# A change to a kernel

A Trainium2 kernel in Tile. Each change is traced through the code before it is run; then its result is given, and at the end why.

## The reference

~~~python
import math
import jax, jax.numpy as jnp
from jax import lax
import numpy as np
D_MODEL = 1024
BATCH = 1
SEQ = 1024
DEPTH = 1
PLE_DIM = 256
MIX_WIDTH = D_MODEL
ATTN_WIDTH = MIX_WIDTH // 2
SGU_WIDTH = MIX_WIDTH - ATTN_WIDTH
HEAD_DIM = 64
N_ATTN_HEADS = ATTN_WIDTH // HEAD_DIM
N_SGU_GROUPS = 4
SGU_GROUP_DIM = SGU_WIDTH // N_SGU_GROUPS
SGU_CHUNK = 128
DILATION_PAIRS = ((128, 1), (512, 4), (2048, 16))
QBLK = 128
D_FF = ((8 * D_MODEL + 3 * 256 - 1) // (3 * 256)) * 256
PROJ_COLS = 3 * ATTN_WIDTH + 2 * SGU_WIDTH
EPS = 1e-6
NEG = -1e30
kernel_name = "hybrid_dilated_attn_gmlp_block"
def rmsnorm(x, g):
    xf = x.astype(jnp.float32)
    y = xf * lax.rsqrt(jnp.mean(xf * xf, axis=-1, keepdims=True) + EPS)
    return (y * g.astype(jnp.float32)).astype(x.dtype)
def layernorm(x, g, b):
    xf = x.astype(jnp.float32)
    mu = jnp.mean(xf, axis=-1, keepdims=True)
    xc = xf - mu
    y = xc * lax.rsqrt(jnp.mean(xc * xc, axis=-1, keepdims=True) + EPS)
    return (y * g.astype(jnp.float32) + b.astype(jnp.float32)).astype(x.dtype)
def dilated_branch(q, k, v, slopes, window, dilation):
    B, H, S, hd = q.shape
    span = dilation * QBLK
    s_pad = -(-S // span) * span
    M = s_pad // dilation
    nb = M // QBLK
    n_steps = window // dilation
    pad = ((0, 0), (0, 0), (0, s_pad - S), (0, 0))
    def to_blocks(t):
        t = jnp.pad(t, pad).reshape(B, H, M, dilation, hd).transpose(0, 1, 3, 2, 4)
        return t.reshape(B, H, dilation, nb, QBLK, hd)
    def with_prev(t):
        prev = jnp.pad(t, ((0, 0), (0, 0), (0, 0), (1, 0), (0, 0), (0, 0)))[:, :, :, :-1]
        return jnp.concatenate([prev, t], axis=-2)
    qb = to_blocks(q)
    kc = with_prev(to_blocks(k))
    vc = with_prev(to_blocks(v))
    s = jnp.einsum('bhrnqc,bhrnkc->bhrnqk', qb, kc)
    qi = jnp.arange(QBLK)[:, None]
    ki = jnp.arange(2 * QBLK)[None, :]
    steps = QBLK + qi - ki
    blk = jnp.arange(nb)[:, None, None]
    valid = (steps >= 0) & (steps <= n_steps) & (blk * QBLK - QBLK + ki >= 0)
    dist = (jnp.clip(steps, 0, None) * dilation).astype(jnp.float32)
    bias = -slopes[:, None, None] * dist[None]
    s = s + bias[None, :, None, None]
    s = jnp.where(valid[None, None, None], s, NEG)
    mx = jnp.max(s, axis=-1, keepdims=True)
    e = jnp.exp(s - mx)
    den = jnp.sum(e, axis=-1)
    o = jnp.einsum('bhrnqk,bhrnkc->bhrnqc', e, vc) / den[..., None]
    lse = mx[..., 0] + jnp.log(den)
    o = o.reshape(B, H, dilation, M, hd).transpose(0, 1, 3, 2, 4).reshape(B, H, s_pad, hd)[:, :, :S]
    lse = lse.reshape(B, H, dilation, M).transpose(0, 1, 3, 2).reshape(B, H, s_pad)[:, :, :S]
    return o, lse
def dilated_attention(q, k, v):
    B, S, _ = q.shape
    dtype = q.dtype
    def heads(t):
        return t.reshape(B, S, N_ATTN_HEADS, HEAD_DIM).transpose(0, 2, 1, 3).astype(jnp.float32)
    qh = heads(q) * (HEAD_DIM ** -0.5)
    kh, vh = heads(k), heads(v)
    slopes = 2.0 ** (-8.0 * (jnp.arange(N_ATTN_HEADS, dtype=jnp.float32) + 1.0) / N_ATTN_HEADS)
    outs, lses = [], []
    for window, dilation in DILATION_PAIRS:
        o, l = dilated_branch(qh, kh, vh, slopes, window, dilation)
        outs.append(o)
        lses.append(l)
    w = jax.nn.softmax(jnp.stack(lses, axis=0), axis=0)
    out = jnp.sum(w[..., None] * jnp.stack(outs, axis=0), axis=0)
    return out.transpose(0, 2, 1, 3).reshape(B, S, ATTN_WIDTH).astype(dtype)
def spatial_gating(u, z, ln_g, ln_b, w_s, b_s):
    B, S, _ = u.shape
    nc = S // SGU_CHUNK
    u = jax.nn.gelu(u).reshape(B, S, N_SGU_GROUPS, SGU_GROUP_DIM)
    z = jax.nn.gelu(z).reshape(B, S, N_SGU_GROUPS, SGU_GROUP_DIM)
    z = layernorm(z, ln_g, ln_b)
    zc = z.reshape(B, nc, SGU_CHUNK, N_SGU_GROUPS, SGU_GROUP_DIM)
    causal = jnp.tril(jnp.ones((SGU_CHUNK, SGU_CHUNK), dtype=w_s.dtype))
    wm = w_s * causal[None]
    mixed = jnp.einsum('gij,bnjgc->bnigc', wm, zc) + b_s.T[None, None, :, :, None]
    out = u * mixed.reshape(B, S, N_SGU_GROUPS, SGU_GROUP_DIM)
    return out.reshape(B, S, SGU_WIDTH)
def setup_inputs(seed: int = 0) -> dict:
    key = jax.random.key(seed)
    ks = jax.random.split(key, 20)
    f32 = jnp.float32
    def nrm(k, shape, scale):
        return jax.random.normal(k, shape, f32) * scale
    def gain(k, shape):
        return 1.0 + 0.05 * jax.random.normal(k, shape, f32)
    L = DEPTH
    return {
        "x": jax.random.normal(ks[0], (BATCH, SEQ, D_MODEL), f32),
        "p": jax.random.normal(ks[1], (DEPTH, BATCH, SEQ, PLE_DIM), f32),
        "ln_pre_mix": gain(ks[2], (L, D_MODEL)),
        "w_in": nrm(ks[3], (L, D_MODEL, PROJ_COLS), D_MODEL ** -0.5),
        "sgu_ln_g": gain(ks[4], (L, SGU_GROUP_DIM)),
        "sgu_ln_b": nrm(ks[5], (L, SGU_GROUP_DIM), 0.02),
        "w_spatial": nrm(ks[6], (L, N_SGU_GROUPS, SGU_CHUNK, SGU_CHUNK), SGU_CHUNK ** -0.5),
        "b_spatial": gain(ks[7], (L, N_SGU_GROUPS, SGU_CHUNK)),
        "attn_out_norm": gain(ks[8], (L, ATTN_WIDTH)),
        "sgu_out_norm": gain(ks[9], (L, SGU_WIDTH)),
        "w_out": nrm(ks[10], (L, MIX_WIDTH, D_MODEL), MIX_WIDTH ** -0.5),
        "ln_post_mix": gain(ks[11], (L, D_MODEL)),
        "ln_pre_ffn": gain(ks[12], (L, D_MODEL)),
        "w_gate_up": nrm(ks[13], (L, D_MODEL, 2 * D_FF), D_MODEL ** -0.5),
        "w_down": nrm(ks[14], (L, D_FF, D_MODEL), D_FF ** -0.5),
        "ln_post_ffn": gain(ks[15], (L, D_MODEL)),
        "w_pe_gate": nrm(ks[16], (L, D_MODEL, D_MODEL), D_MODEL ** -0.5),
        "b_pe_gate": nrm(ks[17], (L, D_MODEL), 0.02),
        "w_pe_proj": nrm(ks[18], (L, PLE_DIM, D_MODEL), PLE_DIM ** -0.5),
    }
def reference(x, p, ln_pre_mix, w_in, sgu_ln_g, sgu_ln_b, w_spatial, b_spatial,
              attn_out_norm, sgu_out_norm, w_out, ln_post_mix, ln_pre_ffn, w_gate_up,
              w_down, ln_post_ffn, w_pe_gate, b_pe_gate, w_pe_proj):
    h = x
    splits = [ATTN_WIDTH, 2 * ATTN_WIDTH, 3 * ATTN_WIDTH, 3 * ATTN_WIDTH + SGU_WIDTH]
    for i in range(DEPTH):
        a = rmsnorm(h, ln_pre_mix[i])
        proj = a @ w_in[i]
        q, k, v, u, z = jnp.split(proj, splits, axis=-1)
        attn = dilated_attention(q, k, v)
        sgu = spatial_gating(u, z, sgu_ln_g[i], sgu_ln_b[i], w_spatial[i], b_spatial[i])
        groups = jnp.concatenate([rmsnorm(attn, attn_out_norm[i]),
                                  rmsnorm(sgu, sgu_out_norm[i])], axis=-1)
        mixed = groups @ w_out[i]
        h = h + rmsnorm(mixed, ln_post_mix[i])
        f = rmsnorm(h, ln_pre_ffn[i])
        g, up = jnp.split(f @ w_gate_up[i], 2, axis=-1)
        y = (jax.nn.silu(g) * up) @ w_down[i]
        h = h + rmsnorm(y, ln_post_ffn[i])
        gate = jax.nn.sigmoid(h @ w_pe_gate[i] + b_pe_gate[i])
        h = h + gate * (p[i] @ w_pe_proj[i])
    return h
_drawn_inputs = setup_inputs
def setup_inputs(seed=0):
    import zlib
    import numpy as np
    out = dict(_drawn_inputs(seed))
    spreads = {}
    factors = {'sgu_ln_g': 15.116, 'sgu_ln_b': 30.38, 'b_pe_gate': 29.152, 'b_spatial': 4.555}
    for name, (base, spread) in spreads.items():
        noise = np.random.default_rng([zlib.crc32(name.encode()), seed]).standard_normal(out[name].shape)
        drawn = base * np.exp(spread * noise) if base else spread * noise
        out[name] = __import__('jax').numpy.asarray(drawn.astype(out[name].dtype))
    for name, factor in factors.items():
        out[name] = (out[name] * factor).astype(out[name].dtype)
    return out
~~~

## The kernel

This version passes the check below.

~~~python
import heapq
from contextlib import ExitStack
import numpy as np
import concourse.bass as bass
import concourse.tile as tile
from concourse import mybir
from concourse._compat import with_exitstack
F32 = mybir.dt.float32
F32R = mybir.dt.float32r
AF = mybir.ActivationFunctionType
ALU = mybir.AluOpType
PSUM = bass.MemoryType.PSUM
P = 128
S = 1024
D = 1024
NT = S // P
KT = D // P
H = 8
HD = 64
AW = 512
FF = 2816
PLE = 256
EPS = 1e-6
NEG = -1e30
DILATIONS = ((128, 1), (512, 4), (2048, 16))
class Weave:
    def __init__(self):
        self.now, self.seq, self.heap = 0.0, 0, []
    def add(self, us):
        self.now += us
    def go(self, gen, after=0.0):
        self.seq += 1
        heapq.heappush(self.heap, (self.now + after, self.seq, gen))
    def pump(self):
        while self.heap and self.heap[0][0] <= self.now:
            _, _, gen = heapq.heappop(self.heap)
            wait = next(gen, None)
            if wait is not None:
                self.go(gen, wait)
    def tick(self, us):
        self.now += us
        self.pump()
    def need(self, ready):
        while not ready():
            self.now = max(self.now, self.heap[0][0])
            self.pump()
@with_exitstack
def hybrid_block(ctx: ExitStack, tc, a, out):
    nc = tc.nc
    mid = ctx.enter_context(tc.tile_pool(name="mid", bufs=50))
    sml = ctx.enter_context(tc.tile_pool(name="sml", bufs=9))
    cst = ctx.enter_context(tc.tile_pool(name="cst", bufs=1))
    tiny = ctx.enter_context(tc.tile_pool(name="tiny", bufs=16))
    psp = ctx.enter_context(tc.tile_pool(name="psp", bufs=8, space=PSUM))
    uid = [0]
    def nm(s):
        uid[0] += 1
        return f"{s}_{uid[0]}"
    def M(dt=F32, shape=(P, 1024)):
        return mid.tile(list(shape), dt, tag="m", name=nm("m"))
    def SM(dt=F32, shape=(P, 512)):
        return sml.tile(list(shape), dt, tag="s", name=nm("s"))
    def PB(shape=(P, 512)):
        return psp.tile(list(shape), F32, tag="p", name=nm("p"))
    def T1(n=1):
        return tiny.tile([P, 8], F32, tag="t", name=nm("t"))[:, :n]
    W = Weave()
    def f32(ap):
        return ap.bitcast(F32)
    def split_lo(lo, x, hi):
        nc.vector.tensor_tensor(out=lo, in0=x, in1=f32(hi), op=ALU.subtract)
    def rows(w, k0, nk, c0, ncol):
        return w[k0 * P : (k0 + nk) * P, c0 : c0 + ncol].rearrange("(k p) n -> p k n", p=P)
    w_in, w_out, w_gu, w_dn = (a[n][0] for n in ("w_in", "w_out", "w_gate_up", "w_down"))
    w_pg, w_pp = a["w_pe_gate"][0], a["w_pe_proj"][0]
    def piece_a(w, c0, kk):
        return (512, [rows(w, 4 * kk + 2 * i, 2, c0, 512) for i in range(2)])
    def piece_2(w, c0, c1):
        return (256, [[rows(w, 4 * i, 4, c, P) for c in (c0, c1)] for i in range(2)])
    def piece_r(w, k0):
        return (1024, [rows(w, k0 + i, 1, 0, 1024) for i in range(2)])
    def load_raw(piece):
        n, parts = piece
        raws = []
        for part in parts:
            raw = M()
            rv = raw.rearrange("p (k n) -> p k n", n=n)
            if isinstance(part, list):
                for i, src in enumerate(part):
                    nc.sync.dma_start(rv[:, :, i * P : (i + 1) * P], src)
            else:
                nc.sync.dma_start(rv, part)
            raws.append(raw)
        return raws
    yd = tc.dram_tile([FF, S], F32, name="yd")
    NG = FF // P // 2
    pieces = []
    for c0 in (1024, 2048, 1536):
        pieces += [piece_a(w_in, c0, kk) for kk in range(2)]
    pieces += [piece_2(w_in, p * P, AW + p * P) for p in range(4)]
    pieces += [piece_a(w_out, nh * 512, kk) for kk in (1, 0) for nh in range(2)]
    for g in range(NG):
        pieces += [piece_r(yd, 2 * g), piece_r(w_dn, 2 * g)]
    pieces.append(piece_r(w_pp, 0))
    pieces += [piece_a(w_pg, nh * 512, kk) for nh in range(2) for kk in range(2)]
    class Stream:
        def __init__(self):
            self.loaded, self.taken, self.ready = 0, 0, {}
        def load(self, delay=8.0):
            i = self.loaded
            self.loaded += 1
            W.go(self.split(i, load_raw(pieces[i]), pieces[i][0]), delay)
        def split(self, i, raws, n):
            got = []
            for raw in raws:
                hi, lo = M(F32R), M(F32R)
                for c in range(2):
                    cs = slice(512 * c, 512 * (c + 1))
                    nc.scalar.copy(hi[:, cs], raw[:, cs])
                    split_lo(lo[:, cs], raw[:, cs], hi[:, cs])
                    if c == 0 or raw is not raws[-1]:
                        yield 1.0
                got += [(hi[:, c : c + n], lo[:, c : c + n]) for c in range(0, 1024, n)]
            self.ready[i] = got
        def ahead(self, n, delay=8.0):
            while self.loaded < min(len(pieces), self.taken + n):
                self.load(delay)
        def take(self, n=1, look=1):
            self.ahead(n + look)
            got = []
            for _ in range(n):
                W.need(lambda: self.taken in self.ready)
                got.append(self.ready.pop(self.taken))
                self.taken += 1
            return got if n > 1 else got[0]
    stream = Stream()
    ident = cst.tile([P, P], F32, name="ident")
    fold = cst.tile([P, HD], F32, name="fold")
    mhalf = cst.tile([P, 8], F32, name="mhalf")
    nc.vector.memset(mhalf, -0.5)
    def bcast(tile_ap, src):
        nc.sync.dma_start(tile_ap, src.partition_broadcast(P))
    def rstd_from(ssq, n, count):
        r = T1(n)
        nc.gpsimd.tensor_scalar(
            out=r, in0=ssq, scalar1=1.0 / count, scalar2=EPS, op0=ALU.mult, op1=ALU.add
        )
        r2 = T1(n)
        nc.gpsimd.tensor_tensor(out=r2, in0=r, in1=mhalf[:, :n], op=ALU.pow)
        return r2
    def sumsq(x, junk):
        acc = T1()
        nc.scalar.activation(junk, x, AF.Square, accum_out=acc)
        return acc
    def norm_apply(dst, x, rstd, g):
        nc.vector.scalar_tensor_tensor(
            out=dst, in0=x, scalar=rstd, in1=g, op0=ALU.mult, op1=ALU.mult
        )
    def transpose_split(src, dst):
        for kk in range(src.shape[1] // 512):
            ps = PB((P, 4, P))
            for j in range(4):
                c = (4 * kk + j) * P
                nc.tensor.transpose(ps[:, j, :], src[:, c : c + P], ident)
            W.add(0.43)
            hi, lo = dst(kk)
            nc.scalar.copy(hi, ps)
            split_lo(lo, ps, hi)
    def mm3(ps, l, r, first, last):
        nc.tensor.matmul(ps, l[0], r[0], start=first, stop=False)
        nc.tensor.matmul(ps, l[0], r[1], start=False, stop=False)
        nc.tensor.matmul(ps, l[1], r[0], start=False, stop=last)
    def gemm(ps, terms):
        for i, (l, r) in enumerate(terms):
            mm3(ps, l, r, i == 0, i == len(terms) - 1)
            W.add(0.648)
            if i % 4 == 3 and i < len(terms) - 1:
                W.pump()
    class Feat:
        def __init__(self):
            self.t, self.done = {}, set()
        def tile(self, half, kp):
            if (half, kp) not in self.t:
                self.t[half, kp] = tuple(M(F32R, (P, 2, 512)) for _ in range(2))
            return self.t[half, kp]
        def fill(self, t, src):
            c = slice((t % 4) * P, (t % 4 + 1) * P)
            for kp in range(4):
                if kp % 2 == 0:
                    ps = PB((P, 4, P))
                    for j in range(4):
                        nc.tensor.transpose(ps[:, j, :], src[:, (2 * kp + j) * P : (2 * kp + j + 1) * P], ident)
                    W.add(0.43)
                v = ps[:, 2 * (kp % 2) : 2 * (kp % 2) + 2, :]
                hi, lo = self.tile(t // 4, kp)
                nc.scalar.copy(hi[:, :, c], v)
                split_lo(lo[:, :, c], v, hi[:, :, c])
            self.done.add(t)
        def need(self, *ts):
            W.need(lambda: all(t in self.done for t in ts))
        def tok(self, t, k):
            c = (t % 4) * P
            return tuple(x[:, k % 2, c : c + P] for x in self.tile(t // 4, k // 2))
        def wide(self, half, k):
            return tuple(x[:, k % 2, :] for x in self.tile(half, k // 2))
    def tok_terms(feat, t, wp):
        return [(feat.tok(t, k), wp[k // 4][k % 4]) for k in range(KT)]
    def feat_terms(feat, half, wp, c):
        return [(tuple(w[:, c] for w in wp[k]), feat.wide(half, k)) for k in range(KT)]
    x = a["x"][0]
    aT = Feat()
    g_pre = M()
    xts = {}
    def x_load(t):
        xts[t] = M()
        nc.sync.dma_start(xts[t], x[t * P : (t + 1) * P, :])
    def x_chain(t):
        xt = xts.pop(t)
        xn = M()
        rstd = rstd_from(sumsq(xt, xn), 1, D)
        norm_apply(xn, xt, rstd, g_pre)
        yield 3.0
        aT.fill(t, xn)
    ones = SM()[:1, :P]
    nc.vector.memset(ones, 1.0)
    g_raw = M()[:1, :]
    nc.sync.dma_start(g_raw, a["ln_pre_mix"])
    x_load(0)
    nc.sync.dma_start(ident, a["c_ident"])
    x_load(1)
    stream.load(4.0)
    x_load(2)
    x_load(3)
    stream.load(9.0)
    x_load(4)
    x_load(5)
    for c in range(2):
        ps = PB()
        nc.tensor.matmul(ps, ones, g_raw[:, c * 512 : (c + 1) * 512], start=True, stop=True)
        nc.scalar.copy(g_pre[:, c * 512 : (c + 1) * 512], ps)
    for t in range(4):
        W.go(x_chain(t), (0.0, 1.0, 3.0, 5.0)[t])
    lng = cst.tile([P, P], F32, name="lng")
    lnb = cst.tile([P, P], F32, name="lnb")
    bsp = cst.tile([P, 4], F32, name="bsp")
    wsp = SM(F32, (P, 4, P))
    wmT = cst.tile([P, 4, P], F32, name="wmT")
    brow = SM()[:4, :P]
    causal = SM()[:, :P]
    nc.sync.dma_start(causal, a["c_causal"])
    nc.sync.dma_start(fold, a["c_fold"])
    bcast(lng, a["sgu_ln_g"][0])
    bcast(lnb, a["sgu_ln_b"][0])
    nc.sync.dma_start(brow, a["b_spatial"][0])
    nc.sync.dma_start(wsp, a["w_spatial"][0].rearrange("g i j -> i g j"))
    def spatial_weights():
        ps = PB((P, 4, P))
        for g in range(4):
            nc.tensor.transpose(ps[:, g, :], wsp[:, g, :], ident)
        nc.vector.tensor_tensor(
            out=wmT, in0=ps, in1=causal.unsqueeze(1).to_broadcast([P, 4, P]), op=ALU.mult
        )
        pb = PB()[:, :4]
        nc.tensor.transpose(pb, brow, ident[:4, :4])
        nc.vector.tensor_copy(bsp, pb)
        W.add(0.5)
        return
        yield
    W.go(spatial_weights(), 20.0)
    vd = tc.dram_tile([S, AW], F32, name="vd")
    sgud = tc.dram_tile([S, AW], F32, name="sgud")
    stream.taken = 2
    for group in range(2):
        banks = [PB() for _ in range(4)]
        for kk in range(2):
            W.need(lambda: kk in stream.ready)
            wv = stream.ready[kk]
            for i in range(4):
                t = 4 * group + i
                aT.need(t)
                for k in range(4):
                    mm3(banks[i], aT.tok(t, 4 * kk + k), wv[k], kk + k == 0, 4 * kk + k == KT - 1)
                W.add(2.6)
                if group == 0 and kk == 0:
                    W.go(x_chain(t + 4), 8.0)
                    if t < 2:
                        x_load(t + 6)
                    else:
                        stream.load(8.0 + t)
                if group == 1 and kk == 0 and i > 1:
                    stream.load()
                if kk == 1:
                    v = SM()
                    nc.scalar.copy(v, banks[i])
                    nc.sync.dma_start(vd[t * P : (t + 1) * P, :], v)
                W.pump()
    del stream.ready[0], stream.ready[1]
    def z_chain(t, z):
        st = T1(8), T1(8), T1(8), T1(8)
        mv = T1(8).rearrange("p (g c) -> p g c", c=2)
        for g in range(4):
            nc.vector.bn_stats(st[g][:, :6], z[:, g, :])
        for g in range(4):
            nc.vector.bn_aggr(mv[:, g, :], st[g][:, :6])
        rs = rstd_from(mv[:, :, 1], 4, 1.0)
        yield 2.0
        for g in range(4):
            nc.vector.tensor_scalar(
                out=z[:, g, :], in0=z[:, g, :], scalar1=mv[:, g, 0:1], scalar2=rs[:, g : g + 1],
                op0=ALU.subtract, op1=ALU.mult,
            )
        nc.vector.tensor_tensor(out=z, in0=z, in1=lng.unsqueeze(1).to_broadcast([P, 4, P]), op=ALU.mult)
        nc.vector.tensor_tensor(out=z, in0=z, in1=lnb.unsqueeze(1).to_broadcast([P, 4, P]), op=ALU.add)
    def mix_chain(t, z, u):
        ps = PB((P, 4, P))
        for g in range(4):
            nc.tensor.matmul(ps[:, g, :], wmT[:, g, :], z[:, g, :], start=True, stop=True)
        W.add(0.9)
        for g in range(4):
            ug = u[:, g * P : (g + 1) * P]
            nc.vector.scalar_tensor_tensor(
                out=ug, in0=ps[:, g, :], scalar=bsp[:, g : g + 1], in1=ug, op0=ALU.add, op1=ALU.mult
            )
        nc.sync.dma_start(sgud[t * P : (t + 1) * P, :], u)
        return
        yield
    wz = stream.take(2, 2)
    wu = stream.take(2, 1)
    for t in range(NT):
        z = SM(F32, (P, 4, P))
        ps = PB()
        gemm(ps, tok_terms(aT, t, wz))
        nc.scalar.activation(z.rearrange("p g c -> p (g c)"), ps, AF.Gelu_apprx_tanh)
        W.go(z_chain(t, z), 0.5)
        ps = PB()
        u = SM()
        gemm(ps, tok_terms(aT, t, wu))
        nc.scalar.activation(u, ps, AF.Gelu_apprx_tanh)
        W.go(mix_chain(t, z, u), 3.0)
        W.pump()
    qk = {}
    def project_qk(pr):
        wp = stream.take(1, 1 if pr < 3 else 2)
        hl = [(M(F32R), M(F32R)) for _ in range(2)]
        for half in range(2):
            cs = slice(half * 512, (half + 1) * 512)
            for n in range(2):
                hi, lo = hl[n]
                ps = PB()
                gemm(ps, feat_terms(aT, half, wp, slice(n * P, (n + 1) * P)))
                sc = HD**-0.5 if n == 0 else 1.0
                nc.scalar.mul(hi[:, cs], ps, sc)
                nc.vector.scalar_tensor_tensor(
                    out=lo[:, cs], in0=ps, scalar=sc, in1=f32(hi[:, cs]),
                    op0=ALU.mult, op1=ALU.subtract,
                )
                W.pump()
        qk[pr] = hl
    att = [M(F32, (P, 2, AW)) for _ in range(4)]
    den = cst.tile([P, H, NT], F32, name="den")
    rden = cst.tile([P, H, NT], F32, name="rden")
    nc.vector.memset(den, 0.0)
    units_left = {t: 4 for t in range(4)}
    after_block = {}
    pairs_out = {}
    def unit(pr, hh, Pq, vhl, bias):
        h = 2 * pr + hh
        (qh, ql), (kh, kl) = qk[pr]
        r = slice(hh * HD, (hh + 1) * HD)
        es = []
        for i in (2 * Pq, 2 * Pq + 1):
            n = P * (i + 1)
            e = M()
            qs = slice(i * P, (i + 1) * P)
            prev = None
            for c0 in range(0, n, 512):
                c1 = min(n, c0 + 512)
                ps = PB()[:, : c1 - c0]
                nc.tensor.matmul(ps, qh[r, qs], kh[r, c0:c1], start=True, stop=False)
                nc.tensor.matmul(ps, qh[r, qs], kl[r, c0:c1], start=False, stop=False)
                nc.tensor.matmul(ps, ql[r, qs], kh[r, c0:c1], start=False, stop=True)
                W.add(3 * max(0.1, 0.216 * (c1 - c0) / 512))
                m = T1()
                o = (7 - i) * P
                nc.vector.tensor_tensor_reduce(
                    out=e[:, c0:c1], in0=ps, in1=bias[:, o + c0 : o + c1], scale=-1.0,
                    scalar=3.0e38 if prev is None else prev, op0=ALU.add, op1=ALU.min, accum_out=m,
                )
                prev = m
            nc.scalar.activation(
                e[:, :n], e[:, :n], AF.Exp, bias=prev, scale=-1.0, accum_out=den[:, h, i : i + 1]
            )
            es.append(e)
            yield 0.3
        yield 3.0
        nj = 2 * Pq + 2
        po = PB()[:, :256]
        todo = []
        def av():
            b, eh, el = todo.pop(0)
            for jj in range(2):
                j = 2 * b + jj
                lone = j == nj - 1
                for s, ee in ((0, eh), (1, el)):
                    nc.tensor.matmul(
                        po[:, P:] if lone else po, vhl[:, j, :],
                        ee[:, jj, :P] if lone else ee[:, jj, :],
                        start=(j == 0 and s == 0), stop=(lone and s == 1),
                    )
                    W.add(0.107)
        for b in range(nj // 2):
            ps = PB((P, 2, 256))
            for jj in range(2):
                j = 2 * b + jj
                lone = j == nj - 1
                for ii in range(1 if lone else 0, 2):
                    c = (ii if not lone else 0) * P
                    nc.tensor.transpose(ps[:, jj, c : c + P], es[ii][:, j * P : (j + 1) * P], ident)
            W.add(0.4)
            w = 512 if b < nj // 2 - 1 else 384
            fl = lambda z: z.rearrange("p a b -> p (a b)")[:, :w]
            eh, el = SM(F32R, (P, 2, 256)), SM(F32R, (P, 2, 256))
            nc.scalar.copy(fl(eh), fl(ps))
            split_lo(fl(el), fl(ps), fl(eh))
            todo.append((b, eh, el))
            yield 0.8
            if len(todo) > 1:
                av()
        yield 1.0
        av()
        oT = M()[:, :256]
        nc.scalar.copy(oT, po)
        yield 1.0
        if (pr, Pq) not in pairs_out:
            pairs_out[pr, Pq] = PB((P, 2, 2, HD))
        pt = pairs_out[pr, Pq]
        for ii in range(2):
            nc.tensor.matmul(pt[:, ii, hh, :], oT[:, ii * P : (ii + 1) * P], fold, start=True, stop=True)
        W.add(0.3)
        t0 = 2 * Pq
        nc.vector.reciprocal(rden[:, h, t0 : t0 + 2], den[:, h, t0 : t0 + 2])
        dst = att[Pq][:, :, h * HD : (h + 1) * HD]
        nc.vector.tensor_tensor(
            out=dst, in0=pt[:, :, hh, :],
            in1=rden[:, h, t0 : t0 + 2].unsqueeze(2).to_broadcast([P, 2, HD]), op=ALU.mult,
        )
        done_units.add((pr, hh, Pq))
        if h == H - 1:
            after_block[Pq]()
    done_units = set()
    def attention(ratio):
        for pr in range(4):
            while pr not in qk:
                yield 1.0
            v = M(F32, (P, 8, P))
            nc.sync.dma_start(
                v, vd[:, pr * P : (pr + 1) * P].rearrange("(j p) c -> p j c", p=P)
            )
            biases, vhls = [], []
            for hh in range(2):
                b = M()
                nc.sync.dma_start(b, a["c_bias"][2 * pr + hh])
                biases.append(b)
            yield 5.0
            for hh in range(2):
                vhl = M(F32R, (P, 8, P))
                src = v[:, :, hh * HD : (hh + 1) * HD]
                nc.scalar.copy(vhl[:, :, 0:HD], src)
                split_lo(vhl[:, :, HD:], src, vhl[:, :, 0:HD])
                vhls.append(vhl)
            for Pq in range(4):
                for hh in range(2):
                    W.go(unit(pr, hh, Pq, vhls[hh], biases[hh]))
                    yield ratio * (0.9 + 1.35 * Pq)
    project_qk(0)
    W.go(attention(1.8))
    for pr in range(1, 4):
        project_qk(pr)
    g_out, g_post, g_ffn = M(), M(), M()
    bcast(g_out[:, :AW], a["attn_out_norm"][0])
    bcast(g_out[:, AW:], a["sgu_out_norm"][0])
    h1d = tc.dram_tile([S, D], F32, name="h1d")
    gs, ga = {}, {}
    def group_chain(t, v, c, dst):
        xn = SM()
        rstd = rstd_from(sumsq(v, xn), 1, AW)
        norm_apply(xn, v, rstd, g_out[:, c])
        yield 3.0
        hl = M(F32R, (P, 2, 4, P))
        transpose_split(xn, lambda kk: (hl[:, 0], hl[:, 1]))
        dst[t] = hl
    def sgu_chain(t):
        u = SM()
        nc.sync.dma_start(u, sgud[t * P : (t + 1) * P, :])
        yield 4.0
        yield from group_chain(t, u, slice(AW, D), gs)
    def half_terms(hl, wp):
        return [((hl[:, 0, k], hl[:, 1, k]), wp[k]) for k in range(4)]
    def attn_done(Pq):
        def run():
            for tt in range(2):
                W.go(group_chain(2 * Pq + tt, att[Pq][:, tt, :], slice(0, AW), ga), 0.5 + tt)
        return run
    for Pq in range(4):
        after_block[Pq] = attn_done(Pq)
    W.go(sgu_chain(0))
    W.go(sgu_chain(1))
    part = [M() for _ in range(NT)]
    ws = stream.take(2, 1)
    for t in range(NT):
        W.need(lambda: t in gs)
        if t + 2 < NT:
            W.go(sgu_chain(t + 2))
        hl = gs.pop(t)
        for nh in range(2):
            ps = PB()
            gemm(ps, half_terms(hl, ws[nh]))
            nc.scalar.copy(part[t][:, nh * 512 : (nh + 1) * 512], ps)
            W.pump()
    bcast(g_post, a["ln_post_mix"][0])
    bcast(g_ffn, a["ln_pre_ffn"][0])
    F = {}
    f_done = set()
    def F_tile(q, kp):
        if (q, kp) not in F:
            F[q, kp] = tuple(M(F32R, (P, 2, 512)) for _ in range(2))
        return F[q, kp]
    def F_fill(q, t, src):
        c = slice(t * P, (t + 1) * P)
        ps = PB((P, 4, P))
        for j in range(4):
            nc.tensor.transpose(ps[:, j, :], src[:, j * P : (j + 1) * P], ident)
        W.add(0.43)
        for i in range(2):
            hi, lo = F_tile(q, i)
            v = ps[:, 2 * i : 2 * i + 2, :]
            nc.scalar.copy(hi[:, :, c], v)
            split_lo(lo[:, :, c], v, hi[:, :, c])
    def token_sum(x, y, op=ALU.add):
        r = SM()
        nc.gpsimd.tensor_tensor(out=r, in0=x, in1=y, op=op)
        return r
    LO, HI = slice(0, 512), slice(512, 1024)
    def h_chain(t, xt):
        m = part[t]
        f = M()
        rstd = rstd_from(sumsq(m, f), 1, D)
        norm_apply(m, m, rstd, g_post)
        nc.vector.tensor_tensor(out=m, in0=m, in1=xt, op=ALU.add)
        nc.sync.dma_start(h1d[t * P : (t + 1) * P, :], m)
        yield 5.0
        rstd = rstd_from(sumsq(m, f), 1, D)
        norm_apply(m, m, rstd, g_ffn)
        if t < 4:
            s5 = token_sum(m[:, LO], m[:, HI])
            yield 5.0
            F_fill(3, t, m[:, LO])
            yield 0.5
            F_fill(5, t, s5)
        else:
            f0 = part[t - 4]
            s2 = token_sum(m[:, LO], m[:, HI])
            s1 = token_sum(f0[:, LO], m[:, HI])
            yield 5.0
            F_fill(4, t - 4, m[:, HI])
            yield 0.5
            F_fill(2, t - 4, s2)
            s6 = token_sum(m[:, LO], f0[:, LO], ALU.subtract)
            yield 0.5
            F_fill(1, t - 4, s1)
            s7 = token_sum(f0[:, HI], m[:, HI], ALU.subtract)
            yield 0.5
            F_fill(6, t - 4, s6)
            yield 0.5
            F_fill(7, t - 4, s7)
        f_done.add(t)
    NN = FF // P
    EARLY = 3
    ORDER = (3, 5, 4, 2, 1, 6, 7)
    t_order = [(n, q) for n in range(EARLY) for q in (3, 5)]
    t_order += [(n, q) for n in range(EARLY) for q in ORDER[2:]]
    t_order += [(n, q) for n in range(EARLY, NN) for q in ORDER]
    t_ready, t_raw, t_used = {}, {}, [0]
    def t_load(n):
        if n < NN and n not in t_raw:
            t_raw[n] = load_raw(piece_2(w_gu, n * P, FF + n * P))
    def t_chain(limit):
        for i, (n, q) in enumerate(t_order):
            while i - t_used[0] >= limit[0]:
                yield 0.5
            if n not in t_raw:
                t_load(n)
                yield 8.0
            if q == 4 and n >= EARLY - 1 or (n, q) == (0, 3):
                t_load(n + 1)
            blk = [[r.rearrange("p (k n) -> p k n", n=2 * P)[:, :, m * P : (m + 1) * P] for m in range(2)] for r in t_raw[n]]
            (w11, w12), (w21, w22) = blk
            x = {2: w11, 5: w22}.get(q)
            if x is None:
                y, z, op = {
                    1: (w11, w22, ALU.add), 3: (w12, w22, ALU.subtract), 4: (w21, w11, ALU.subtract),
                    6: (w11, w12, ALU.add), 7: (w21, w22, ALU.add),
                }[q]
                x = SM(F32, (P, 4, P))
                nc.gpsimd.tensor_tensor(out=x, in0=y, in1=z, op=op)
                yield 1.0
            hl = M(F32R, (P, 2, 4, P))
            nc.scalar.copy(hl[:, 0], x)
            split_lo(hl[:, 1], x, hl[:, 0])
            t_ready[n, q] = hl
            yield 0.8
    t_limit = [6]
    wa = stream.take(2, 0)
    for t in range(NT):
        W.need(lambda: t in ga)
        if t == 2:
            W.go(t_chain(t_limit))
        hl = ga.pop(t)
        xt = M()
        nc.sync.dma_start(xt, x[t * P : (t + 1) * P, :])
        for nh in range(2):
            ps = PB()
            gemm(ps, half_terms(hl, wa[nh]))
            dst = part[t][:, nh * 512 : (nh + 1) * 512]
            nc.vector.tensor_tensor(out=dst, in0=ps, in1=dst, op=ALU.add)
            W.pump()
        W.go(h_chain(t, xt), 0.5)
    def product(n, q):
        W.need(lambda: (n, q) in t_ready)
        hl = t_ready.pop((n, q))
        t_used[0] += 1
        ps = PB()
        gemm(ps, [
            ((hl[:, 0, k], hl[:, 1, k]), tuple(f[:, k % 2, :] for f in F[q, k // 2])) for k in range(4)
        ])
        W.pump()
        return ps
    def tt(out, x, y, op=ALU.add):
        nc.vector.tensor_tensor(out=out, in0=x, in1=y, op=op)
    early = {}
    def products_35(n):
        up0, up1 = SM(), SM()
        nc.scalar.copy(up1, product(n, 3))
        m5 = product(n, 5)
        tt(up0, m5, up1)
        early[n] = (m5, up0, up1)
    def glu(n, half, gate, up):
        nc.scalar.activation(gate, gate, AF.Silu)
        tt(up, gate, up, ALU.mult)
        nc.sync.dma_start(yd[n * P : (n + 1) * P, half * 512 : (half + 1) * 512], up)
    def gate_up(n):
        if n not in early:
            products_35(n)
        m5, up0, up1 = early.pop(n)
        gate0, gate1 = SM(), SM()
        nc.scalar.copy(gate1, product(n, 4))
        tt(gate0, gate1, m5, ALU.subtract)
        m2 = product(n, 2)
        tt(gate1, m2, gate1)
        tt(up1, up1, m2, ALU.subtract)
        m1 = product(n, 1)
        tt(gate0, m1, gate0)
        tt(up1, m1, up1)
        tt(up1, product(n, 6), up1)
        glu(n, 1, gate1, up1)
        tt(gate0, product(n, 7), gate0)
        glu(n, 0, gate0, up0)
    W.need(lambda: all(t in f_done for t in range(4)))
    for n in range(EARLY):
        products_35(n)
    W.need(lambda: len(f_done) == NT)
    t_limit[0] = 8
    for n in range(NN):
        if n >= NN - 2:
            stream.ahead(n - NN + 3)
        gate_up(n)
    acc = [None] * NT
    def down(gs_):
        ops = stream.take(2 * len(gs_), min(4, 2 * len(gs_)))
        for t in range(NT):
            ts = slice(t * P, (t + 1) * P)
            if gs_[0] == 0:
                acc[t] = M()
            for nh in range(2):
                cs = slice(nh * 512, (nh + 1) * 512)
                ps = PB()
                gemm(ps, [
                    (tuple(v[:, ts] for v in ops[2 * i][k]), tuple(v[:, cs] for v in ops[2 * i + 1][k]))
                    for i in range(len(gs_)) for k in range(2)
                ])
                dst = acc[t][:, cs]
                if gs_[0] == 0:
                    nc.vector.tensor_copy(dst, ps)
                else:
                    tt(dst, ps, dst)
                W.pump()
            if gs_[-1] == NG - 1:
                W.go(ffn_out(t), 0.5)
    p = a["p"][0][0]
    h2s = {}
    embedded = [0]
    gains = []
    def ffn_out(t):
        y = acc[t]
        g_pf = gains[0]
        h1 = M()
        nc.sync.dma_start(h1, h1d[t * P : (t + 1) * P, :])
        junk = M()
        rstd = rstd_from(sumsq(y, junk), 1, D)
        norm_apply(y, y, rstd, g_pf)
        tt(y, y, h1)
        yield 5.0
        while t > embedded[0] + 2:
            yield 1.0
        hT = M(F32R, (P, 8, P)), M(F32R, (P, 8, P))
        transpose_split(y, lambda kk: tuple(v[:, 4 * kk : 4 * kk + 4] for v in hT))
        h2s[t] = (y, hT)
    def embed_prep():
        for src in ("ln_post_ffn", "b_pe_gate"):
            g = M()
            bcast(g, a[src][0])
            gains.append(g)
    pT = []
    def p_chain():
        pT.extend((M(F32R), M(F32R)) for _ in range(2))
        for t in range(0, NT, 2):
            pt = SM()
            nc.sync.dma_start(
                pt.rearrange("p (t c) -> p t c", t=2),
                p[t * P : (t + 2) * P, :].rearrange("(t p) c -> p t c", p=P),
            )
            yield 5.0
            ps = PB((P, 4, P))
            for k in range(2):
                for i in range(2):
                    c = i * PLE + k * P
                    nc.tensor.transpose(ps[:, 2 * k + i, :], pt[:, c : c + P], ident)
            W.add(0.43)
            for k in range(2):
                v = ps[:, 2 * k : 2 * k + 2, :].rearrange("p t c -> p (t c)")
                hi, lo = (w[:, t * P : (t + 2) * P] for w in pT[k])
                nc.scalar.copy(hi, v)
                split_lo(lo, v, hi)
    for g in range(0, NG - 1, 2):
        if g == NG - 3:
            embed_prep()
        down([g, g + 1])
    W.go(p_chain())
    down([NG - 1])
    wpp = stream.take(1, 1)
    pps = {}
    for t in range(NT):
        ts = slice(t * P, (t + 1) * P)
        pps[t] = M()
        for nh in range(2):
            cs = slice(nh * 512, (nh + 1) * 512)
            ps = PB()
            gemm(ps, [(tuple(v[:, ts] for v in pT[k]), tuple(v[:, cs] for v in wpp[k])) for k in range(2)])
            nc.scalar.copy(pps[t][:, cs], ps)
            W.pump()
        stream.ahead(min(4, 1 + t // 2))
    wpg = stream.take(4, 0)
    b_pe = gains[1]
    for t in range(NT):
        W.need(lambda: t in h2s)
        h2, hT = h2s[t]
        ts = slice(t * P, (t + 1) * P)
        for nh in range(2):
            cs = slice(nh * 512, (nh + 1) * 512)
            ps = PB()
            gemm(ps, [((hT[0][:, k], hT[1][:, k]), wpg[2 * nh + k // 4][k % 4]) for k in range(KT)])
            gate = SM()
            tt(gate, ps, b_pe[:, cs])
            nc.scalar.activation(gate, gate, AF.Sigmoid)
            tt(gate, pps[t][:, cs], gate, ALU.mult)
            tt(gate, gate, h2[:, cs])
            nc.sync.dma_start(out[0][ts, cs], gate)
            W.pump()
        embedded[0] = t + 1
def shape_constants():
    row = np.arange(P)[:, None]
    col = np.arange(S)[None, :]
    dist = row + (S - P) - col
    count = sum(
        ((dist >= 0) & (dist % d == 0) & (dist <= w)).astype(np.int64) for w, d in DILATIONS
    )
    logc = np.where(count > 0, np.log(np.maximum(count, 1)), NEG)
    slopes = 2.0 ** -(np.arange(H) + 1.0)
    return {
        "c_causal": np.triu(np.ones((P, P), np.float32)),
        "c_ident": np.eye(P, dtype=np.float32),
        "c_fold": np.tile(np.eye(HD), (2, 1)).astype(np.float32),
        "c_bias": (logc - slopes[:, None, None] * dist).astype(np.float32),
    }
_INS = ['x', 'p', 'ln_pre_mix', 'w_in', 'sgu_ln_g', 'sgu_ln_b', 'w_spatial', 'b_spatial',
        'attn_out_norm', 'sgu_out_norm', 'w_out', 'ln_post_mix', 'ln_pre_ffn', 'w_gate_up',
        'w_down', 'ln_post_ffn', 'w_pe_gate', 'b_pe_gate', 'w_pe_proj']
def kernel(**inputs):
    import concourse.bacc as bacc
    from concourse.bass_utils import run_bass_kernel_spmd
    nc = bacc.Bacc("TRN2", target_bir_lowering=False, num_devices=1, dynamic_dma_scratch_size=1024)
    arrays, aps = {}, {}
    given = {n: np.ascontiguousarray(inputs[n]) for n in _INS}
    given.update(shape_constants())
    for name, v in given.items():
        arrays[f"in_{name}"] = v
        aps[name] = nc.dram_tensor(f"in_{name}", v.shape, mybir.dt.from_np(v.dtype), kind="ExternalInput").ap()
    out = nc.dram_tensor("out_0", (1, S, D), F32, kind="ExternalOutput").ap()
    with tile.TileContext(nc) as tc:
        hybrid_block(tc, aps, out)
    r = run_bass_kernel_spmd(nc, [arrays], core_ids=[0])
    return r.results[0]["out_0"]
~~~

## The check

Each version is built for the chip and then run in the instruction-level simulator with its race detector on. The run must end, and the outputs must be finite and agree with the reference within bounds. A version can fail by a data race, a semaphore race, a deadlock, NaN or inf, wrong values, a read of memory that it has not written, or a refusal by the build. The simulator fills memory that was never written with NaN and refuses most reads of bytes that still belong to an earlier tile. Tile gives a tile its slot at its first write; tiles of one tag take their slots in the order in which the code first writes them, while other ready work may be reordered; a deadlock over slots is found when the kernel is built.

## Change 1, to the kernel above

~~~diff
--- before.py
+++ after.py
@@ -47,8 +47,8 @@
 @with_exitstack
 def hybrid_block(ctx: ExitStack, tc, a, out):
     nc = tc.nc
-    mid = ctx.enter_context(tc.tile_pool(name="mid", bufs=50))
-    sml = ctx.enter_context(tc.tile_pool(name="sml", bufs=9))
+    mid = ctx.enter_context(tc.tile_pool(name="mid", bufs=47))
+    sml = ctx.enter_context(tc.tile_pool(name="sml", bufs=14))
     cst = ctx.enter_context(tc.tile_pool(name="cst", bufs=1))
     tiny = ctx.enter_context(tc.tile_pool(name="tiny", bufs=16))
     psp = ctx.enter_context(tc.tile_pool(name="psp", bufs=8, space=PSUM))
@@ -92,15 +92,12 @@
                 nc.sync.dma_start(rv, part)
             raws.append(raw)
         return raws
-    yd = tc.dram_tile([FF, S], F32, name="yd")
     NG = FF // P // 2
     pieces = []
     for c0 in (1024, 2048, 1536):
         pieces += [piece_a(w_in, c0, kk) for kk in range(2)]
     pieces += [piece_2(w_in, p * P, AW + p * P) for p in range(4)]
     pieces += [piece_a(w_out, nh * 512, kk) for kk in (1, 0) for nh in range(2)]
-    for g in range(NG):
-        pieces += [piece_r(yd, 2 * g), piece_r(w_dn, 2 * g)]
     pieces.append(piece_r(w_pp, 0))
     pieces += [piece_a(w_pg, nh * 512, kk) for nh in range(2) for kk in range(2)]
     class Stream:
@@ -644,10 +641,29 @@
         m5 = product(n, 5)
         tt(up0, m5, up1)
         early[n] = (m5, up0, up1)
+    sd = tc.dram_tile([7, NG, P, 512], F32, name="sd")
+    y_even, stored = [], set()
+    def put(q, g, v):
+        nc.sync.dma_start(sd[q - 1, g], v)
+        stored.add((q, g))
     def glu(n, half, gate, up):
         nc.scalar.activation(gate, gate, AF.Silu)
         tt(up, gate, up, ALU.mult)
-        nc.sync.dma_start(yd[n * P : (n + 1) * P, half * 512 : (half + 1) * 512], up)
+    def glu_sums(n, y0, y1):
+        if n % 2 == 0:
+            y_even[:] = [y0, y1]
+            put(3, n // 2, y0)
+            return
+        g = n // 2
+        e0, e1 = y_even
+        s1, s2, s5 = SM(), SM(), SM()
+        sums = ((1, s1, e0, y1, ALU.add), (2, s2, e1, y1, ALU.add), (5, s5, e0, y0, ALU.add),
+                (6, e1, e1, e0, ALU.subtract), (7, y0, y0, y1, ALU.subtract))
+        put(4, g, y1)
+        for q, dst, u, v, op in sums:
+            nc.gpsimd.tensor_tensor(out=dst, in0=u, in1=v, op=op)
+            put(q, g, dst)
+            yield 1.0
     def gate_up(n):
         if n not in early:
             products_35(n)
@@ -665,37 +681,63 @@
         glu(n, 1, gate1, up1)
         tt(gate0, product(n, 7), gate0)
         glu(n, 0, gate0, up0)
+        W.go(glu_sums(n, up0, up1), 2.0)
+    d_slots = [(q, g) for q in (5, 3, 2, 4, 1, 7, 6) for g in range(NG)]
+    d_ready, d_used, d_raw, w_raw, w_loaded = {}, [0], {}, {}, set()
+    LEAD = 6
+    BLOCKS = {1: ((0, 0), (1, 1), ALU.add), 2: ((0, 0),), 3: ((0, 1), (1, 1), ALU.subtract),
+              4: ((1, 0), (0, 0), ALU.subtract), 5: ((1, 1),), 6: ((0, 0), (0, 1), ALU.add),
+              7: ((1, 0), (1, 1), ALU.add)}
+    def d_load():
+        for i, (q, g) in enumerate(d_slots):
+            while i - d_used[0] >= LEAD + 4:
+                yield 0.7
+            for j, m in BLOCKS[q][:2]:
+                if (g, j) not in w_raw:
+                    w_raw[g, j] = M()
+                if (g, j, m) not in w_loaded:
+                    w_loaded.add((g, j, m))
+                    cs = slice(m * 512, (m + 1) * 512)
+                    nc.sync.dma_start(w_raw[g, j][:, cs], w_dn[(2 * g + j) * P : (2 * g + j + 1) * P, cs])
+            if g % 2 == 0:
+                r = M(F32, (P, 2, 512))
+                n = min(2, NG - g)
+                while not all((q, g + k) in stored for k in range(n)):
+                    yield 0.7
+                nc.sync.dma_start(r[:, :n], sd[q - 1, g : g + n].rearrange("g p c -> p g c"))
+                for k in range(n):
+                    d_raw[q, g + k] = r[:, k]
+    def d_chain():
+        yield 6.0
+        for i, (q, g) in enumerate(d_slots):
+            while i - d_used[0] >= LEAD or (q, g) not in d_raw:
+                yield 0.5
+            ops = BLOCKS[q]
+            b = [w_raw[g, j][:, m * 512 : (m + 1) * 512] for j, m in ops[:2]]
+            if len(b) == 2:
+                x = SM()
+                nc.gpsimd.tensor_tensor(out=x, in0=b[0], in1=b[1], op=ops[2])
+            else:
+                x = b[0]
+            sv, tv = M(F32R, (P, 2, 512)), M(F32R, (P, 2, 512))
+            y = d_raw.pop((q, g))
+            nc.scalar.copy(sv[:, 0], y)
+            split_lo(sv[:, 1], y, sv[:, 0])
+            yield 0.8
+            nc.scalar.copy(tv[:, 0], x)
+            split_lo(tv[:, 1], x, tv[:, 0])
+            d_ready[q, g] = (sv, tv)
     W.need(lambda: all(t in f_done for t in range(4)))
     for n in range(EARLY):
         products_35(n)
     W.need(lambda: len(f_done) == NT)
     t_limit[0] = 8
     for n in range(NN):
-        if n >= NN - 2:
-            stream.ahead(n - NN + 3)
+        if n == NN - 1:
+            W.go(d_load())
+            W.go(d_chain())
         gate_up(n)
-    acc = [None] * NT
-    def down(gs_):
-        ops = stream.take(2 * len(gs_), min(4, 2 * len(gs_)))
-        for t in range(NT):
-            ts = slice(t * P, (t + 1) * P)
-            if gs_[0] == 0:
-                acc[t] = M()
-            for nh in range(2):
-                cs = slice(nh * 512, (nh + 1) * 512)
-                ps = PB()
-                gemm(ps, [
-                    (tuple(v[:, ts] for v in ops[2 * i][k]), tuple(v[:, cs] for v in ops[2 * i + 1][k]))
-                    for i in range(len(gs_)) for k in range(2)
-                ])
-                dst = acc[t][:, cs]
-                if gs_[0] == 0:
-                    nc.vector.tensor_copy(dst, ps)
-                else:
-                    tt(dst, ps, dst)
-                W.pump()
-            if gs_[-1] == NG - 1:
-                W.go(ffn_out(t), 0.5)
+    acc = {}
     p = a["p"][0][0]
     h2s = {}
     embedded = [0]
@@ -741,12 +783,45 @@
                 hi, lo = (w[:, t * P : (t + 2) * P] for w in pT[k])
                 nc.scalar.copy(hi, v)
                 split_lo(lo, v, hi)
-    for g in range(0, NG - 1, 2):
-        if g == NG - 3:
-            embed_prep()
-        down([g, g + 1])
-    W.go(p_chain())
-    down([NG - 1])
+    def gather(t, m, ps, sign=1):
+        dst = acc[t][:, m * 512 : (m + 1) * 512]
+        if (t, m) not in touched:
+            touched.add((t, m))
+            nc.scalar.mul(dst, ps, float(sign))
+        elif sign > 0:
+            tt(dst, ps, dst)
+        else:
+            tt(dst, dst, ps, ALU.subtract)
+    touched = set()
+    USES = {5: ((0, 1, 1), (0, 0, -1)), 3: ((0, 1, 1), (1, 1, 1)), 2: ((1, 0, 1), (1, 1, -1)),
+            4: ((0, 0, 1), (1, 0, 1)), 1: ((0, 0, 1), (1, 1, 1)), 7: ((0, 0, 1),), 6: ((1, 1, 1),)}
+    for t in range(NT):
+        acc[t] = M()
+    for i, (q, g) in enumerate(d_slots):
+        if g == 0:
+            banks = [PB() for _ in range(4)]
+            if q == 4:
+                embed_prep()
+            if q == 6:
+                stream.ahead(1)
+                W.go(p_chain(), 4.0)
+        if (q, g) == (6, 6):
+            stream.ahead(2)
+        W.need(lambda: (q, g) in d_ready)
+        sv, tv = d_ready.pop((q, g))
+        d_used[0] += 1
+        for b in range(4):
+            mm3(
+                banks[b], tuple(sv[:, h, b * P : (b + 1) * P] for h in range(2)),
+                (tv[:, 0], tv[:, 1]), g == 0, g == NG - 1,
+            )
+            if g == NG - 1:
+                for half, m, sign in USES[q]:
+                    gather(4 * half + b, m, banks[b], sign)
+                if q in (7, 6):
+                    W.go(ffn_out(b + (4 if q == 6 else 0)), 1.0)
+            if b % 2:
+                W.tick(1.296)
     wpp = stream.take(1, 1)
     pps = {}
     for t in range(NT):
~~~

### Trace

1. The diff, hunk by hunk.
 - Pools: `mid` goes from 50 to 47 slots of 4096 B and `sml` from 9 to 14 slots of 2048 B.
 - `yd` and the 22 stream pieces of `yd` and `w_dn` go; `pieces` runs straight from `w_out` to `w_pp` and `w_pg`.
 - `glu` no longer stores. New DRAM tile `sd` [7, 11, 128, 512], with `put` and `glu_sums` (tag `s`, GpSimd).
 - `gate_up` queues `glu_sums`. New `d_load` and `d_chain` use tag `m`, and `x` uses tag `s`.
 - `down` is replaced by seven products over 11 pairs, with four banks per product, `gather`, and new places for `embed_prep`, `p_chain` and `ffn_out`.

2. Space. Before: 50·4096 + 9·2048 = 223232 B. After: 47·4096 + 14·2048 = 221184 B. The other pools are unchanged, so the total falls by 2048 B. PSUM keeps 8 banks. Closed.

3. Is the algebra right? Let A11 = e0, A21 = e1 (even n) and A12 = y0, A22 = y1 (odd n). Let B be `w_raw[g, j]` by column half m.
 - Stored operands: 1 = e0+y1, 2 = e1+y1, 3 = e0, 4 = y1, 5 = e0+y0, 6 = e1−e0, 7 = y0−y1.
 - `BLOCKS`: 1 = B11+B22, 2 = B11, 3 = B12−B22, 4 = B21−B11, 5 = B22, 6 = B11+B12, 7 = B21+B22.
 - These are Strassen's factors. `USES` gives C11 = −M5+M4+M1+M7, C12 = M5+M3, C21 = M2+M4, C22 = M3−M2+M1+M6, all correct.
 - `gather`'s first touch of (0,0) is `nc.scalar.mul(dst, ps, float(sign))` with −1. Later negative terms use `dst - ps`. No half is read before being touched.

4. Do in-place updates in `glu_sums` spoil another operand? The order is s1, s2, s5, then `e1 = e1 - e0`, then `y0 = y0 - y1`. e1's last other use is s2 and y0's is s5. The stored e0 and y1 are never modified. For n=0, `y_even` is set at the first pump of `gate_up(1)`. For n=1, the pair is captured in locals before `glu_sums(2)` replaces the list. The GpSimd operands are all SBUF. Closed by `e0, e1 = y_even`.

5. Is `sd` read before it is written? `d_load` holds until `(q, g + k) in stored`. At (5,10) this waits on `glu_sums(21)`, which is queued at the end of `gate_up(21)`, and `W.need` keeps pumping it. For g=10, n=1: only `r[:, 0]` is written and only that is read. The DRAM write-to-read dependency goes through Tile.

6. `d_raw` for an odd g is set one iteration before that g's weights are loaded. Can `d_chain` arrive first? After an even i, `d_load` goes to i+1 at once unless `i - d_used[0] >= 10`. `d_chain` may use only i < `d_used` + 6. The loader is polled at each pump, and there are two pumps per increment of `d_used`. The weights are therefore emitted well before. (3,g) adds j=0, m=1; (2,g) adds j=0, m=0; (4,g) adds j=1, m=0, each guarded by `w_loaded`. Closed.

7. Matmul operands. `sv[:, h, b*P:(b+1)*P]` is 128 stationary columns and `tv[:, 0]` is 512 moving columns, both F32R written by a copy and `split_lo`. The output is a whole 2 KiB bank. The start flag is at g==0 on the first of three matmuls, the stop at g==10. Each group owns its bank, which matters because the Trainium skill's page on PSUM says the first matmul of a group clears the bits of the entire bank in its quadrants. Other transposes take other tiles.

8. PSUM slots. Four banks are live in a product; `ffn_out` and `p_chain` add short ones. Each bank of product q is read by `gather` before the banks of the next q are first written. At the changeover `early` is empty. No cycle.

9. Tag `s`. Worst in steady state: e0, e1, y0, y1 (4), the next n's up0, up1, gate0, gate1 (4), s1, s2, s5 (3), and one or two `x`: 13 of 14. Early: n=2's ups 2, gates 2, pair 4, sums 3, `x` 1 to 2, which is 13. Fits.

10. Tag `m` in the down phase.
 - During q=4: `w_raw` 22, `acc` 8, `gains` 2, which is 32. At the b==1 tick, entry k has 2 tiles, k+1..k+5 have 10, and k+6 has its `sv`, so 13. `r` holds at most 3. That is 48 against 47.
 - Is that a deadlock? Entry k's remaining matmuls for b=2,3 need only their PSUM banks (already written except at g==0) and `tv`, `sv` already filled. They take no new `m` slot, so they can go ahead and free two; k+1..k+5 can follow within the same product. The excess is a stall and no cycle.

11. Changeover at n=21. `F` holds 28 tiles, the last `hl` about 7, raw 2; `d_load` adds 10 weight tiles and 5 `r`. Added up these exceed 47, but they are not all live at once: the products of n=21 free `F` and `hl`. They need PSUM, tag `s` and, one at a time, their own `hl` of tag `m`. The first `d_chain` slots (q=5) use `x = b[0]` and take no `s` tile. No cycle found.

12. Products 7 and 6 and the tail. By q=6 all j=1 weights are dead and about five j=0 remain. Adding `acc` 8, `gains` 2, chain 13, `hT` 6, `pT` 4 and one piece 6 gives 44, and it falls from there. The tail holds `pps` 8, `acc` 8, `gains` 2, `hT` 6, `wpg` 16 and raw 2: 42.

13. Is `pT` filled in code order before `gemm` reads it? q=6 has 22 ticks of 1.296. By the ticks' own time alone, `p_chain` starts at tick 4 and fills at ticks 8, 12, 16 and 20. It is done before the product ends, and added time only helps. `embed_prep` at q==4 fills `gains` before `ffn_out` at q==7. Token halves match: half 0 is complete after M7, half 1 after M6.

14. Earlier phases at 47 slots. With `aT` 16, `qk` up to 16, `att` 4, biases and `vhl` 4, weights and `e` tiles, code order already exceeds 50, so the kernel relied on draining. With three slots fewer the margin narrows. Nothing counted shows a cycle, but the exact weave order cannot be totalled by hand. This stays open as the main risk.

15. Weighing. Algebra, ordering, operands and space all close. The riskiest new access is `d_chain`'s read of `w_raw`, closed by step 6's bound of 6 against 10. The only live doubt is a slot deadlock from `bufs=47`, most likely in the attention phase. The forecast is a pass.

Verdict before the run: it passes the check (chance of passing: 72 in 100).

### Result

The version passed the check.

## Why change 1 passed

A near version produced NaN or inf:

~~~text
NonfiniteError: sd_4981 has 65536 nan elements, 100%
~~~

From that version to this one:

~~~diff
--- before.py
+++ after.py
@@ -643,7 +643,8 @@
         early[n] = (m5, up0, up1)
     sd = tc.dram_tile([7, NG, P, 512], F32, name="sd")
-    y_even = []
+    y_even, stored = [], set()
     def put(q, g, v):
         nc.sync.dma_start(sd[q - 1, g], v)
+        stored.add((q, g))
     def glu(n, half, gate, up):
         nc.scalar.activation(gate, gate, AF.Silu)
@@ -702,4 +703,6 @@
                 r = M(F32, (P, 2, 512))
                 n = min(2, NG - g)
+                while not all((q, g + k) in stored for k in range(n)):
+                    yield 0.7
                 nc.sync.dma_start(r[:, :n], sd[q - 1, g : g + n].rearrange("g p c -> p g c"))
                 for k in range(n):
@@ -800,4 +803,9 @@
             if q == 4:
                 embed_prep()
+            if q == 6:
+                stream.ahead(1)
+                W.go(p_chain(), 4.0)
+        if (q, g) == (6, 6):
+            stream.ahead(2)
         W.need(lambda: (q, g) in d_ready)
         sv, tv = d_ready.pop((q, g))
@@ -815,5 +823,4 @@
             if b % 2:
                 W.tick(1.296)
-    W.go(p_chain())
     wpp = stream.take(1, 1)
     pps = {}
~~~

The easiest place to break is the DRAM round trip through `sd`. `d_load` and `glu_sums` are two separately timed generators, and a dependency is recorded in the order in which instructions are emitted. A load emitted before its store therefore waits for nothing. This follows from the code and from how Tile tracks accesses; the message agrees.

`while not all((q, g + k) in stored for k in range(n))` keeps the load behind `put`, which adds to `stored` only after its `dma_start`. The near version lacks both; its other differing lines move `p_chain` and add `stream.ahead` calls, and none of them touches `sd`. Its message, 65536 NaN elements at 100%, matches one `sd[q - 1, g]` block of 128 × 512, never written when read.

The message does not name the block; likely it is (5, 10). `d_load` runs ahead by `LEAD + 4`, so it reaches entry 10 as soon as `d_used` is 1. `glu_sums` for n=21 starts 2.0 after `gate_up(21)` and puts q=5 only fourth, after q=4, 1 and 2 and two `yield 1.0`. The blocks up to (5, 9) come from sums emitted no later than `gate_up(20)`.

With the guard, the load polls every 0.7, and the main loop's `W.need` and `W.tick` keep the sums advancing, so the wait ends.

On a chip. No chip run of this version is shown, and a pass in the simulator leaves that open.

The trace in hindsight. The forecast was right. Step 5 decided it: it named (5,10), the guard and the pump that ends the wait, which is the hazard that the near version met. Two steps slip without changing the verdict. Step 6 says "after an even i" where the code tests an even g, and since each product has 11 entries the two differ in every second product. Step 15 called the read of `w_raw` the riskiest new access, while the near version failed on the load from `sd`. Recounts agree: 223232 and 221184 B, 48 against 47 in step 10, and, by the ticks' own time alone, `p_chain` at ticks 4, 8, 12, 16 and 20. Step 14 left the weave order open. The pass settles it, and the slot waits of steps 10 and 11, for the build: no slot deadlock.

To carry over. When a change sends data through DRAM between two independently timed generators, check that the code emits each store before the load of the same block. A dependency tracker cannot order a read behind a write that has not been emitted yet.
